# A change to a kernel

A Trainium2 kernel in Tile. Each change is traced through the code before it is run; then its result is given, and at the end why.

## The inputs

From the reference program:

~~~python
D_MODEL = 1024
BATCH = 1
SEQ = 256
DEPTH = 2
HEAD_DIM = 64
N_HEADS = D_MODEL // HEAD_DIM
N_SB_HEADS = N_HEADS // 2
N_MOBA_HEADS = N_HEADS - N_SB_HEADS
N_FOX_HEADS = N_HEADS
Q_BLOCK = 128
MOBA_BLOCK = 256
MOBA_TOPK = 3
ROPE_THETA = 10000.0
MEM_LEN = 256
XA_HEADS = 4
XA_HEAD_DIM = 64
XA_DIM = XA_HEADS * XA_HEAD_DIM
D_FF = 2816
CONV_WIDTH = 3
RMS_EPS = 1e-6
NEG_INF = -1e9
N_EVEN = (DEPTH + 1) // 2
N_ODD = DEPTH // 2
kernel_name = "hybrid_stickbreak_moba_fox_convffn"
_drawn_inputs = setup_inputs
def setup_inputs(seed: int = 0) -> dict:
    key = jax.random.key(seed)
    ks = jax.random.split(key, 24)
    nrm = lambda k, shape, s: jax.random.normal(k, shape, jnp.float32) * s
    D = D_MODEL
    positions = jnp.broadcast_to(jnp.arange(SEQ, dtype=jnp.int32)[None, :], (BATCH, SEQ))
    fox_b_f = (jnp.broadcast_to(jnp.linspace(1.0, 4.0, N_FOX_HEADS, dtype=jnp.float32), (N_ODD, N_FOX_HEADS))
               + nrm(ks[9], (N_ODD, N_FOX_HEADS), 0.1))
    return {
        "x": nrm(ks[0], (BATCH, SEQ, D), 1.0),
        "mem": nrm(ks[1], (BATCH, MEM_LEN, D), 1.0),
        "positions": positions,
        "norm_mix_g": 1.0 + nrm(ks[2], (DEPTH, D), 0.02),
        "norm_xa_g": 1.0 + nrm(ks[3], (DEPTH, D), 0.02),
        "norm_mem_g": 1.0 + nrm(ks[4], (DEPTH, D), 0.02),
        "norm_ffn_g": 1.0 + nrm(ks[5], (DEPTH, D), 0.02),
        "ab_w_in": nrm(ks[6], (N_EVEN, D, 3 * D), D ** -0.5),
        "ab_w_out": nrm(ks[7], (N_EVEN, D, D), D ** -0.5),
        "fox_w_in": nrm(ks[8], (N_ODD, D, 3 * D + N_FOX_HEADS), D ** -0.5),
        "fox_b_f": fox_b_f,
        "fox_w_out": nrm(ks[10], (N_ODD, D, D), D ** -0.5),
        "xa_w_q": nrm(ks[11], (DEPTH, D, XA_DIM), D ** -0.5),
        "xa_w_kv": nrm(ks[12], (DEPTH, D, 2 * XA_DIM), D ** -0.5),
        "xa_w_out": nrm(ks[13], (DEPTH, XA_DIM, D), XA_DIM ** -0.5),
        "ffn_w_up": nrm(ks[14], (DEPTH, D, 2 * D_FF), D ** -0.5),
        "ffn_conv_w": nrm(ks[15], (DEPTH, CONV_WIDTH, 2 * D_FF), CONV_WIDTH ** -0.5),
        "ffn_conv_b": nrm(ks[16], (DEPTH, 2 * D_FF), 0.02),
        "ffn_w_down": nrm(ks[17], (DEPTH, D_FF, D), D_FF ** -0.5),
        "final_norm_g": 1.0 + nrm(ks[18], (D,), 0.02),
    }
def setup_inputs(seed=0):
    import zlib
    import numpy as np
    out = dict(_drawn_inputs(seed))
    spreads = {}
    factors = {'norm_mix_g': 3.379,
     'norm_xa_g': 8.0,
     'norm_mem_g': 8.0,
     'norm_ffn_g': 2.732,
     'ffn_conv_b': 2.902,
     'final_norm_g': 2.9}
    for name, (base, spread) in spreads.items():
        noise = np.random.default_rng([zlib.crc32(name.encode()), seed]).standard_normal(out[name].shape)
        drawn = base * np.exp(spread * noise) if base else spread * noise
        out[name] = __import__('jax').numpy.asarray(drawn.astype(out[name].dtype))
    for name, factor in factors.items():
        out[name] = (out[name] * factor).astype(out[name].dtype)
    return out
~~~

## The kernel

This version passes the check below.

~~~python
from contextlib import ExitStack
import numpy as np
import concourse.bass as bass
import concourse.tile as tile
from concourse import mybir
from concourse._compat import with_exitstack
F32 = mybir.dt.float32
F32R = mybir.dt.float32r
BF16 = mybir.dt.bfloat16
I32 = mybir.dt.int32
AF = mybir.ActivationFunctionType
ALU = mybir.AluOpType
AX = mybir.AxisListType
P = 128
T = 256
D = 1024
KD = D // P
DH = 64
DFF = 2816
KF = DFF // P
BLK = 1024
EPS = 1e-6
SCALE = DH ** -0.5
MASKED = -1e30
G_MIX, G_XA, G_MEM, G_FFN, G_FIN = 0, 16, 32, 48, 64
C_CONV = 72
C_BF = C_CONV + 2 * 4 * 2 * KF
C_FREQ = C_BF + 1
N_SMALL = C_FREQ + 1
K_ID, K_TRI, K_NONE, K_ONE, K_ROT, K_MASK = 0, 128, 256, 384, 512, 640
N_CONST = 640 + 384
DOWN = ((0, 8), (8, 15), (15, 22))
TWO_PI = 6.283185307179586
MAGIC = 12582912.0
def _pieces():
    rest, out = TWO_PI, []
    for bits in (8, 8, 8, 24):
        e = int(np.floor(np.log2(rest)))
        q = 2.0 ** (e - bits + 1)
        c = float(np.floor(rest / q) * q)
        out.append(c)
        rest -= c
    return out
class Block:
    def __init__(self, hi, lo):
        self.hi = hi
        self.lo = lo
@with_exitstack
def trunk(ctx: ExitStack, tc: tile.TileContext, a: dict, out: bass.AP):
    nc = tc.nc
    pool = lambda name, bufs=1, **kw: ctx.enter_context(tc.tile_pool(name=name, bufs=bufs, **kw))
    cst = pool("cst")
    wraw = pool("wraw", 7)
    wsp = pool("wsp", 5)
    act = pool("act", 1)
    tmp = pool("tmp", 2)
    psA = pool("psA", 3, space=bass.MemoryType.PSUM)
    psS = pool("psS", 2, space=bass.MemoryType.PSUM)
    psT = pool("psT", 2, space=bass.MemoryType.PSUM)
    psM = pool("psM", 1, space=bass.MemoryType.PSUM)
    def bank(pl, tag, width=512):
        return pl.tile([P, 512], F32, tag=tag, name=tag)[:, :width]
    def block(src, cols=BLK):
        raw = wraw.tile([P, BLK], F32, tag="raw", name="raw")
        hi = wsp.tile([P, BLK], F32R, tag="whi", name="whi")
        lo = wsp.tile([P, BLK], F32R, tag="wlo", name="wlo")
        s = slice(0, cols)
        nc.sync.dma_start(raw[:, s], src)
        nc.scalar.activation(hi[:, s], raw[:, s], AF.Copy)
        nc.vector.tensor_sub(lo[:, s], raw[:, s], hi[:, s].bitcast(F32))
        return Block(hi, lo)
    xT = [act.tile([P, T], F32, tag=f"h{k}", name=f"h{k}") for k in range(KD)]
    for k in range(KD):
        nc.sync.dma_start(xT[k], a["x"][:, k * T:(k + 1) * T])
    small = cst.tile([P, N_SMALL], F32, name="small")
    nc.sync.dma_start(small, a["small"])
    const = cst.tile([P, N_CONST], F32, name="const")
    ident = const[:, K_ID:K_ID + P]
    tri = const[:, K_TRI:K_TRI + P]
    negones = const[:, K_NONE:K_NONE + P]
    ones = const[:, K_ONE:K_ONE + P]
    rot = const[:, K_ROT:K_ROT + P]
    cmask = const[:, K_MASK:K_MASK + 384]
    half = cst.tile([P, 2], F32, name="half")
    nc.gpsimd.memset(half, -0.5)
    def col(c):
        return small[:, c:c + 1]
    def split_ps(ps, hi, lo):
        nc.scalar.activation(hi, ps, AF.Copy)
        nc.vector.tensor_sub(lo, ps, hi.bitcast(F32))
    def split_scaled(src, g, hi, lo):
        nc.scalar.activation(hi, src, AF.Copy, scale=g)
        nc.vector.scalar_tensor_tensor(lo, src, g, hi.bitcast(F32), op0=ALU.mult, op1=ALU.subtract)
    class Stats:
        def __init__(self):
            self.acc = None
            self.n = 0
        def add(self, h):
            sq = tmp.tile([P, T], F32, tag="sq", name="sq", bufs=3)
            nc.scalar.activation(sq, h, AF.Square)
            self.n += 1
            if self.n == KD:
                self.last = sq
            elif self.acc is None:
                self.acc = sq
            else:
                nc.gpsimd.tensor_tensor(sq, sq, self.acc, op=ALU.add)
                self.acc = sq
        def finish(self, row=True, keep=""):
            ps = bank(psM, "misc")
            for t in range(2):
                s = slice(t * P, (t + 1) * P)
                nc.tensor.matmul(ps[:, 2 * t:2 * t + 1], self.acc[:, s], ones[:, 0:1], start=True, stop=False)
                nc.tensor.matmul(ps[:, 2 * t:2 * t + 1], self.last[:, s], ones[:, 0:1], start=False, stop=True)
            ms = tmp.tile([P, 2], F32, tag="ms", name="ms")
            nc.vector.tensor_scalar(ms, ps[:, 0:4:2], 1.0 / D, EPS, op0=ALU.mult, op1=ALU.add)
            r = act.tile([P, 2], F32, tag="rcol" + keep, name="rcol", bufs=1 if keep else 2)
            nc.gpsimd.tensor_tensor(r, ms, half, op=ALU.pow)
            dg = tmp.tile([P, T], F32, tag="diag", name="diag", bufs=1)
            for t in range(2):
                nc.vector.tensor_scalar(dg[:, t * P:(t + 1) * P], ident, r[:, t:t + 1], None, op0=ALU.mult)
            pb = bank(psM, "misc")
            nc.tensor.matmul(pb[:, :T], ones, dg, start=True, stop=True)
            rb = act.tile([P, T], F32, tag="rrow" + keep, name="rrow", bufs=1 if keep else 2)
            nc.scalar.copy(rb, pb[:, :T])
            return r, rb
    def normed(h, g0, tag, stats=None):
        hs, ls = [], []
        for k in range(KD):
            hi = act.tile([P, T], F32R, tag=tag + "h", name=tag + "h", bufs=NB[tag])
            lo = act.tile([P, T], F32R, tag=tag + "l", name=tag + "l", bufs=NB[tag])
            split_scaled(h[k], col(g0 + k), hi, lo)
            hs.append(hi)
            ls.append(lo)
        return hs, ls
    NB = {"x": 8, "g": 22}
    def proj(b, off, xs, k0=0, ps=None, first=True, last=True, m=P):
        xh, xl = xs
        ps = bank(psA, "acc", T) if ps is None else ps
        n = len(xh)
        for k in range(n):
            s = slice(off + k * m, off + k * m + m)
            nc.tensor.matmul(ps[:m], b.hi[:, s], xh[k], start=first and k == 0, stop=False)
            nc.tensor.matmul(ps[:m], b.hi[:, s], xl[k], start=False, stop=False)
            nc.tensor.matmul(ps[:m], b.lo[:, s], xh[k], start=False, stop=last and k == n - 1)
        return ps
    def proj_nat(bs, xs, t):
        xh, xl = xs
        ps = bank(psA, "acc", T)
        s = slice(t * P, (t + 1) * P)
        for k in range(KD):
            b = bs[k // 4]
            w = slice((k % 4) * T, (k % 4 + 1) * T)
            nc.tensor.matmul(ps, xh[k][:, s], b.hi[:, w], start=k == 0, stop=False)
            nc.tensor.matmul(ps, xh[k][:, s], b.lo[:, w], start=False, stop=False)
            nc.tensor.matmul(ps, xl[k][:, s], b.hi[:, w], start=False, stop=k == KD - 1)
        return ps
    def head_out(po, hb, v, vc, pt):
        nc.tensor.matmul(po[hb:hb + DH, 0:T], v[0][:, vc:vc + DH], pt[:, 0:T], start=True, stop=False)
        nc.tensor.matmul(po[hb:hb + DH, P:T], v[1][:, vc:vc + DH], pt[:, T:T + P], start=False, stop=True)
    def pair_split(po):
        oh = act.tile([P, T], F32R, tag="gh", name="oh", bufs=NB["g"])
        ol = act.tile([P, T], F32R, tag="gl", name="ol", bufs=NB["g"])
        split_ps(po, oh, ol)
        return oh, ol
    def stick_scores(q, k, hb):
        h = slice(hb, hb + DH)
        z = bank(psS, "sc", 384)
        nc.tensor.matmul(z[:, 0:T], k[h, 0:P], q[h, 0:T], start=True, stop=True)
        nc.tensor.matmul(z[:, T:384], k[h, P:T], q[h, P:T], start=False, stop=True, skip_group_check=True)
        e = tmp.tile([P, 384], F32, tag="s1", name="s1")
        nc.scalar.activation(e, z, AF.Abs)
        nc.scalar.activation(e, e, AF.Exp, scale=-1.0)
        nc.scalar.activation(e, e, AF.Ln, bias=1.0)
        sp = tmp.tile([P, 384], F32, tag="s2", name="s2")
        nc.vector.scalar_tensor_tensor(sp, z, 0.0, e, op0=ALU.max, op1=ALU.add)
        for c in (0, T):
            nc.gpsimd.affine_select(sp[:, c:c + P], sp[:, c:c + P], [[1, P]], ALU.is_gt, 0.0,
                                    base=0, channel_multiplier=-1)
        acc = dict(start=False, stop=True, skip_group_check=True)
        nc.tensor.matmul(z[:, 0:T], tri, sp[:, 0:T], **acc)
        nc.tensor.matmul(z[:, T:384], tri, sp[:, T:384], **acc)
        nc.tensor.matmul(z[:, P:T], negones, sp[:, T:384], **acc)
        pt = tmp.tile([P, 384], F32, tag="pt", name="pt", bufs=3)
        nc.scalar.activation(pt, z, AF.Exp)
        for c in (0, T):
            nc.gpsimd.affine_select(pt[:, c:c + P], pt[:, c:c + P], [[1, P]], ALU.is_gt, 0.0,
                                    base=0, channel_multiplier=-1)
        return pt
    def soft_scores(q, k, hb, decay=None):
        h = slice(hb, hb + DH)
        s = bank(psS, "sc", 384)
        for c, qs, n in ((P, slice(P, T), T), (0, slice(0, P), P)):
            d = s[:, c:c + n]
            nc.tensor.matmul(d, q[h, qs], k[h, 0:n], start=c > 0, stop=decay is None, skip_group_check=True)
            if decay is not None:
                nc.tensor.matmul(d, decay[0][:, qs], decay[1][:, 0:n], start=False, stop=True, skip_group_check=True)
        p = tmp.tile([P, 384], F32, tag="s1", name="s1")
        mx = tmp.tile([P, 2], F32, tag="mx", name="mx")
        sm = tmp.tile([P, 2], F32, tag="sm", name="sm")
        cut = (slice(0, P), slice(P, 384))
        for i, c in enumerate(cut):
            nc.vector.tensor_tensor_reduce(p[:, c], s[:, c], cmask[:, c], 1.0, -3.0e38, op0=ALU.add, op1=ALU.max,
                                           accum_out=mx[:, i:i + 1])
        nc.vector.tensor_scalar(mx, mx, -1.0, None, op0=ALU.mult)
        for i, c in enumerate(cut):
            nc.scalar.activation(p[:, c], p[:, c], AF.Exp, bias=mx[:, i:i + 1], accum_out=sm[:, i:i + 1])
        nc.vector.reciprocal(sm, sm)
        for i, c in enumerate(cut):
            nc.vector.tensor_scalar(p[:, c], p[:, c], sm[:, i:i + 1], None, op0=ALU.mult)
        ps = bank(psT, "tr", 384)
        for c in (0, P, T):
            nc.tensor.transpose(ps[:, c:c + P], p[:, c:c + P], ident)
        pt = tmp.tile([P, 384], F32, tag="pt", name="pt", bufs=3)
        nc.scalar.copy(pt, ps)
        return pt
    def rope_tables():
        pi = act.tile([P, T], I32, tag="gh", name="ropei", bufs=NB["g"])
        nc.sync.dma_start(pi, a["positions"].partition_broadcast(P))
        f = lambda n: act.tile([P, T], F32, tag="gh", name=n, bufs=NB["g"])
        ang, kk, kh, kp = f("ra"), f("rk"), f("rh"), f("rp")
        eng = nc.gpsimd
        eng.tensor_copy(ang, pi)
        eng.tensor_scalar(ang, ang, col(C_FREQ), None, op0=ALU.mult)
        c = _pieces()
        def reduce(parts):
            eng.tensor_scalar(kk, ang, 1.0 / TWO_PI, MAGIC, op0=ALU.mult, op1=ALU.add)
            eng.tensor_scalar(kk, kk, -MAGIC, None, op0=ALU.add)
            if parts:
                eng.tensor_scalar(kh, kk, MAGIC * 2048.0, -MAGIC * 2048.0, op0=ALU.add, op1=ALU.add)
                eng.tensor_tensor(kk, kk, kh, op=ALU.subtract)
            for i, ci in enumerate(c):
                for n in (kh, kk) if parts else (kk,):
                    eng.tensor_scalar(kp, n, ci, None, op0=ALU.mult)
                    eng.tensor_tensor(ang, ang, kp, op=ALU.subtract)
        reduce(True)
        reduce(False)
        pi_f = float(np.nextafter(np.float32(np.pi), np.float32(0)))
        eng.tensor_scalar(ang, ang, pi_f, -pi_f, op0=ALU.min, op1=ALU.max)
        sin = cst.tile([P, T], F32, name="sin")
        cos = cst.tile([P, T], F32, name="cos")
        nc.scalar.activation(sin, ang, AF.Sin)
        nc.scalar.activation(cos, ang, AF.Sin, scale=0.5)
        eng.tensor_tensor(cos, cos, cos, op=ALU.mult)
        eng.tensor_scalar(cos, cos, -2.0, 1.0, op0=ALU.mult, op1=ALU.add)
        return sin, cos
    def rope(x, sin, cos):
        ps = bank(psM, "misc", T)
        nc.tensor.matmul(ps, rot, x, start=True, stop=True)
        t = tmp.tile([P, T], F32, tag="rt", name="rt")
        nc.vector.tensor_mul(t, ps, sin)
        nc.gpsimd.tensor_tensor(x, x, cos, op=ALU.mult)
        nc.vector.tensor_add(x, x, t)
    def decay_rows(xs, rb):
        b = block(a["fox_f"], 8 * 16)
        ps = proj(b, 0, xs, m=16)
        f = lambda n: act.tile([P, T], F32, tag="gh", name=n, bufs=NB["g"])[:16]
        fb = lambda n: act.tile([P, 2 * T], BF16, tag="gl", name=n, bufs=NB["g"])[:16, :T]
        x, e, u, w = f("fx"), f("fe"), f("fu"), f("fw")
        nc.vector.tensor_mul(x, ps[:16], rb[:16])
        nc.vector.tensor_scalar(x, x, small[:16, C_BF:C_BF + 1], None, op0=ALU.add)
        nc.scalar.activation(e, x, AF.Abs)
        nc.scalar.activation(e, e, AF.Exp, scale=-1.0)
        nc.vector.tensor_scalar(u, e, 1.0, None, op0=ALU.add)
        nc.scalar.activation(w, u, AF.Ln)
        nc.vector.scalar_tensor_tensor(u, u, -1.0, e, op0=ALU.add, op1=ALU.subtract)
        nc.vector.tensor_sub(w, w, u)
        nc.vector.scalar_tensor_tensor(x, x, 0.0, w, op0=ALU.min, op1=ALU.subtract)
        one = f("fone")
        nc.vector.memset(one, 1.0)
        c = f("fc")
        nc.vector.tensor_tensor_scan(c, one, x, 0.0, op0=ALU.mult, op1=ALU.add)
        parts = []
        for i in range(3):
            p = fb(f"fp{i}")
            nc.vector.tensor_copy(p, c)
            if i < 2:
                nc.vector.tensor_sub(c, c, p)
            n = fb(f"fn{i}")
            nc.vector.tensor_scalar(n, p, -1.0, None, op0=ALU.mult)
            parts.append((p, n))
        ct = tmp.tile([P, 4, T], BF16, tag="ct", name="ct", bufs=1)
        cs = tmp.tile([P, 4, T], BF16, tag="cs", name="cs", bufs=1)
        nc.gpsimd.memset(ct, 1.0)
        nc.gpsimd.memset(cs, 1.0)
        for i, (p, n) in enumerate(parts):
            for g in range(4):
                nc.sync.dma_start(ct[32 * g + i:32 * g + i + 1], p[4 * g:4 * g + 4])
                nc.sync.dma_start(cs[32 * g + 3 + i:32 * g + 4 + i], n[4 * g:4 * g + 4])
        return lambda h: (ct[32 * (h // 4):32 * (h // 4) + 6, h % 4], cs[32 * (h // 4):32 * (h // 4) + 6, h % 4])
    def residual(h, j, ps, stats):
        nc.vector.tensor_add(h[j], ps, h[j])
        stats.add(h[j])
    def qkv_pair(w, xs, rb):
        res = []
        for i, nm in enumerate(("q", "k")):
            ps = proj(block(w[i]), 0, xs)
            x = tmp.tile([P, T], F32, tag=nm, name=nm, bufs=3)
            if nm == "q":
                nc.vector.scalar_tensor_tensor(x, ps, SCALE, rb, op0=ALU.mult, op1=ALU.mult)
            else:
                nc.vector.tensor_mul(x, ps, rb)
            res.append(x)
        return res
    def values(w, xs, rc, tag, bufs):
        v = []
        b = [block(w[0]), block(w[1])]
        for t in range(2):
            ps = proj_nat(b, xs, t)
            x = tmp.tile([P, T], F32, tag=tag, name=tag, bufs=bufs)
            nc.scalar.activation(x, ps, AF.Copy, scale=rc[:, t:t + 1])
            v.append(x)
        return v
    def mixer(h, stats, g0, w, w_out, layer, filler):
        xs = normed(h, g0, "x")
        r, rb = stats.finish()
        oh, ol = [], []
        if layer == 0:
            sincos = rope_tables()
        else:
            decay = decay_rows(xs, rb)
        for g in range(4):
            qk = [qkv_pair(w[6 * g:6 * g + 2], xs, rb)]
            v = values(w[6 * g + 2:6 * g + 4], xs, r, "v", 4)
            qk.append(qkv_pair(w[6 * g + 4:6 * g + 6], xs, rb))
            for pr in range(2):
                q, k = qk[pr]
                if layer == 0 and g >= 2:
                    rope(q, *sincos)
                    rope(k, *sincos)
                po = bank(psA, "acc", T)
                for hh in range(2):
                    if layer == 0 and g < 2:
                        pt = stick_scores(q, k, hh * DH)
                    elif layer == 0:
                        pt = soft_scores(q, k, hh * DH)
                    else:
                        pt = soft_scores(q, k, hh * DH, decay(4 * g + 2 * pr + hh))
                    head_out(po, hh * DH, v, (2 * pr + hh) * DH, pt)
                a_, b_ = pair_split(po)
                oh.append(a_)
                ol.append(b_)
        res = filler()
        st = Stats()
        for j in range(KD):
            residual(h, j, proj(block(w_out[j]), 0, (oh, ol)), st)
        return st, res
    def mem_keys(layer):
        xs = normed(memT, G_MEM + 8 * layer, "g")
        ks = []
        for i in range(2):
            ps = proj(block(a["xa_k"][layer, i]), 0, xs)
            x = tmp.tile([P, T], F32, tag="mk", name="mk", bufs=2)
            nc.vector.tensor_mul(x, ps, rbm)
            ks.append(x)
        return xs, ks
    def cross(h, stats, layer, memory):
        xs = normed(h, G_XA + 8 * layer, "x")
        r, rb = stats.finish()
        ms, ks = memory
        qs = []
        for i in range(2):
            ps = proj(block(a["xa_q"][layer, i]), 0, xs)
            x = tmp.tile([P, T], F32, tag="mq", name="mq", bufs=2)
            nc.vector.scalar_tensor_tensor(x, ps, SCALE, rb, op0=ALU.mult, op1=ALU.mult)
            qs.append(x)
        probs = []
        vals = None
        for hh in range(4):
            q, k, hb = qs[hh // 2], ks[hh // 2], (hh % 2) * DH
            hs = slice(hb, hb + DH)
            s = bank(psS, "sc")
            for t in range(2):
                nc.tensor.matmul(s[:, t * T:(t + 1) * T], q[hs, t * P:(t + 1) * P], k[hs], start=t == 0, stop=True,
                                 skip_group_check=True)
            mx = tmp.tile([P, 2], F32, tag="mx", name="mx")
            sm = tmp.tile([P, 2], F32, tag="sm", name="sm")
            nc.vector.tensor_reduce(mx, s.rearrange("p (t m) -> p t m", t=2), AX.X, ALU.max, negate=True)
            p = tmp.tile([P, 512], F32, tag="wide", name="xp", bufs=6)
            for t in range(2):
                c = slice(t * T, (t + 1) * T)
                nc.scalar.activation(p[:, c], s[:, c], AF.Exp, bias=mx[:, t:t + 1], accum_out=sm[:, t:t + 1])
            nc.vector.reciprocal(sm, sm)
            for t in range(2):
                c = slice(t * T, (t + 1) * T)
                nc.vector.tensor_scalar(p[:, c], p[:, c], sm[:, t:t + 1], None, op0=ALU.mult)
            ps = bank(psT, "tr")
            for t in range(2):
                for m in range(2):
                    nc.tensor.transpose(ps[:, m * T + t * P:m * T + (t + 1) * P],
                                        p[:, t * T + m * P:t * T + (m + 1) * P], ident)
            pt = tmp.tile([P, 512], F32, tag="wide", name="xpt", bufs=6)
            nc.scalar.copy(pt, ps)
            probs.append(pt)
        vals = values(a["xa_v"][layer], ms, rm, "mv", 2)
        oh, ol = [], []
        for pr in range(2):
            po = bank(psA, "acc", T)
            for hh in range(2):
                hb = hh * DH
                vc = (2 * pr + hh) * DH
                for m in range(2):
                    nc.tensor.matmul(po[hb:hb + DH], vals[m][:, vc:vc + DH],
                                     probs[2 * pr + hh][:, m * T:(m + 1) * T], start=m == 0, stop=m == 1)
            a_, b_ = pair_split(po)
            oh.append(a_)
            ol.append(b_)
        st = Stats()
        for j in range(KD):
            if j % 4 == 0:
                b = block(a["xa_o"][layer, j // 4])
            residual(h, j, proj(b, (j % 4) * 2 * P, (oh, ol)), st)
        return st
    def ffn(h, stats, layer):
        xs = normed(h, G_FFN + 8 * layer, "x")
        r, rb = stats.finish(row=True)
        gh, gl = [], []
        base = C_CONV + layer * 4 * 2 * KF
        for f in range(KF):
            u = tmp.tile([P, 2 * T], F32, tag="wide", name="u", bufs=6)
            c = tmp.tile([P, 2 * T], F32, tag="wide", name="c", bufs=6)
            for i in range(2):
                j = base + (i * KF + f) * 4
                o = i * T
                ps = proj(block(a["up"][layer, 2 * f + i]), 0, xs)
                nc.vector.tensor_mul(u[:, o:o + T], ps, rb)
                nc.scalar.activation(c[:, o:o + T], u[:, o:o + T], AF.Identity, scale=col(j + 2), bias=col(j + 3))
                for d in (1, 2):
                    nc.vector.scalar_tensor_tensor(c[:, o + d:o + T], u[:, o:o + T - d], col(j + 2 - d),
                                                   c[:, o + d:o + T], op0=ALU.mult, op1=ALU.add)
            gate, val = c[:, 0:T], c[:, T:2 * T]
            nc.scalar.activation(gate, gate, AF.Silu)
            nc.vector.tensor_mul(gate, gate, val)
            hi = act.tile([P, T], F32R, tag="gh", name="gh", bufs=NB["g"])
            lo = act.tile([P, T], F32R, tag="gl", name="gl", bufs=NB["g"])
            split_ps(gate, hi, lo)
            gh.append(hi)
            gl.append(lo)
        st = Stats()
        for j in range(KD):
            ps = None
            for i, (k0, k1) in enumerate(DOWN):
                b = block(a["down"][layer, j, :, k0 * P:k1 * P], (k1 - k0) * P)
                ps = proj(b, 0, (gh[k0:k1], gl[k0:k1]), ps=ps, first=i == 0, last=k1 == KF)
            residual(h, j, ps, st)
        return st
    st = Stats()
    for k in range(KD):
        st.add(xT[k])
    nc.sync.dma_start(const, a["const"])
    memT = []
    for k in range(KD):
        memT.append(cst.tile([P, T], F32, name=f"mem{k}"))
    def load_memory():
        ms = Stats()
        for k in range(KD):
            nc.sync.dma_start(memT[k], a["mem"][:, k * T:(k + 1) * T])
            ms.add(memT[k])
        return ms.finish(keep="m")
    h = xT
    rm = rbm = None
    for layer in range(2):
        def filler():
            nonlocal rm, rbm
            if layer == 0:
                rm, rbm = load_memory()
            return mem_keys(layer)
        w_in, w_out = (a["ab_in"], a["ab_out"]) if layer == 0 else (a["fox_in"], a["fox_out"])
        st, memory = mixer(h, st, G_MIX + 8 * layer, w_in, w_out, layer, filler)
        st = cross(h, st, layer, memory)
        st = ffn(h, st, layer)
    r, rb = st.finish()
    for k in range(KD):
        o = tmp.tile([P, 2 * T], F32, tag="wide", name="out", bufs=6)[:, :T]
        nc.vector.scalar_tensor_tensor(o, h[k], col(G_FIN + k), rb, op0=ALU.mult, op1=ALU.mult)
        nc.sync.dma_start(out[k * P:(k + 1) * P, :], o)
def _layout(inp):
    c = np.ascontiguousarray
    def kt(w):
        return w.reshape(w.shape[0] // P, P, w.shape[1]).transpose(1, 0, 2)
    def tiles(w, js):
        k = kt(w)
        return np.concatenate([k[:, :, j * P:(j + 1) * P].reshape(P, -1) for j in js], axis=1)
    def qkv(w):
        k = kt(w)
        out = []
        for g in range(4):
            out += [tiles(w, [j]) for j in (2 * g, KD + 2 * g)]
            out += [k[:, i:i + 4, 2 * D + g * T:2 * D + (g + 1) * T].reshape(P, -1) for i in (0, 4)]
            out += [tiles(w, [j]) for j in (2 * g + 1, KD + 2 * g + 1)]
        return c(np.stack(out))
    d = {}
    d["x"] = c(kt(inp["x"][0].T).reshape(P, -1))
    d["mem"] = c(kt(inp["mem"][0].T).reshape(P, -1))
    d["positions"] = c(inp["positions"][0])
    d["ab_in"] = qkv(inp["ab_w_in"][0])
    fox = inp["fox_w_in"][0]
    d["fox_in"] = qkv(fox[:, :3 * D])
    d["fox_f"] = c(kt(fox[:, 3 * D:]).reshape(P, -1))
    for n, w in (("ab_out", inp["ab_w_out"][0]), ("fox_out", inp["fox_w_out"][0])):
        d[n] = c(np.stack([tiles(w, [j]) for j in range(KD)]))
    st = lambda f, ws: c(np.stack([np.stack(f(w)) for w in ws]))
    d["xa_q"] = st(lambda w: [tiles(w, [j]) for j in range(2)], inp["xa_w_q"])
    d["xa_k"] = st(lambda w: [tiles(w, [j]) for j in range(2)], inp["xa_w_kv"])
    d["xa_v"] = st(lambda w: [kt(w[:, T:])[:, i:i + 4].reshape(P, -1) for i in (0, 4)], inp["xa_w_kv"])
    d["xa_o"] = st(lambda w: [tiles(w, range(i, i + 4)) for i in (0, 4)], inp["xa_w_out"])
    d["up"] = st(lambda w: [tiles(w, [i * KF + f]) for f in range(KF) for i in range(2)], inp["ffn_w_up"])
    d["down"] = st(lambda w: [tiles(w, [j]) for j in range(KD)], inp["ffn_w_down"])
    small = np.zeros((P, N_SMALL), np.float32)
    vec = lambda v: v.reshape(-1, P).T
    for base, n in ((G_MIX, "norm_mix_g"), (G_XA, "norm_xa_g"), (G_MEM, "norm_mem_g"), (G_FFN, "norm_ffn_g")):
        for l in range(2):
            small[:, base + 8 * l:base + 8 * l + 8] = vec(inp[n][l])
    small[:, G_FIN:G_FIN + 8] = vec(inp["final_norm_g"])
    for l in range(2):
        for i in range(4):
            v = inp["ffn_conv_w"][l, i] if i < 3 else inp["ffn_conv_b"][l]
            small[:, C_CONV + l * 8 * KF + i:C_CONV + (l + 1) * 8 * KF:4] = vec(v)
    small[:16, C_BF] = inp["fox_b_f"][0]
    freq = (10000.0 ** (-np.arange(DH // 2) / (DH // 2))).astype(np.float32)
    small[:, C_FREQ] = np.tile(freq, 4)
    d["small"] = small
    const = np.zeros((P, N_CONST), np.float32)
    i = np.arange(P)
    const[:, K_ID:K_ID + P] = np.eye(P)
    const[:, K_TRI:K_TRI + P] = np.where(i[:, None] >= i[None, :], -1.0, 0.0)
    const[:, K_NONE:K_NONE + P] = -1.0
    const[:, K_ONE:K_ONE + P] = 1.0
    for m in range(P):
        if m % DH < DH // 2:
            const[m + DH // 2, K_ROT + m] = -1.0
        else:
            const[m - DH // 2, K_ROT + m] = 1.0
    diag = np.where(i[:, None] >= i[None, :], 0.0, MASKED)
    const[:, K_MASK:K_MASK + P] = diag
    const[:, K_MASK + T:K_MASK + 384] = diag
    d["const"] = const
    return d
def kernel(**inputs):
    import concourse.bacc as bacc
    from concourse.bass_utils import run_bass_kernel_spmd
    inp = {k: np.asarray(v) for k, v in inputs.items()}
    arrays = _layout(inp)
    nc = bacc.Bacc("TRN2", target_bir_lowering=False, num_devices=1)
    aps = {n: nc.dram_tensor(n, v.shape, mybir.dt.from_np(v.dtype), kind="ExternalInput").ap()
           for n, v in arrays.items()}
    out = nc.dram_tensor("out", (D, T), F32, kind="ExternalOutput").ap()
    with tile.TileContext(nc) as tc:
        trunk(tc, aps, out)
    r = run_bass_kernel_spmd(nc, [arrays], core_ids=[0])
    return np.ascontiguousarray(r.results[0]["out"].T).reshape(1, T, D)
~~~

## The check

Each version is built for the chip and then run in the instruction-level simulator with its race detector on. The run must end, and the outputs must be finite and agree with the reference within bounds. A version can fail by a data race, a semaphore race, a deadlock, NaN or inf, wrong values, a read of memory that it has not written, or a refusal by the build. The simulator fills memory that was never written with NaN and refuses most reads of bytes that still belong to an earlier tile. Tile gives a tile its slot at its first write; tiles of one tag take their slots in the order in which the code first writes them, while other ready work may be reordered; a deadlock over slots is found when the kernel is built. The race detector takes semaphore waits and drains, with what follows from them, as order. Queue order serves between TensorE's matmuls and transposes, except in the row-tile case below; on another engine it does not order a compute instruction's write after an earlier compute instruction's read, whatever the distance. It also counts as data races, when nothing orders them, two engines on one PSUM bank and 32-partition quadrant, reads included; two matmuls from different row tiles of one tiling mode into one bank and quadrant; and two Pool instructions in which different Q7 cores both read or both write the same 16 partitions, the cores being counted from each operand's start partition. A wait on an engine's compute instruction covers its earlier compute instructions. Most reads of SBUF or PSUM bytes last written under another tensor's name are refused, padding included.

## Change 1, to the kernel above

~~~diff
--- before.py
+++ after.py
@@ -27,7 +27,7 @@
 C_BF = C_CONV + 2 * 4 * 2 * KF
 C_FREQ = C_BF + 1
 N_SMALL = C_FREQ + 1
-K_ID, K_TRI, K_NONE, K_ONE, K_ROT, K_MASK = 0, 128, 256, 384, 512, 640
+K_ID, K_ONE, K_TRI, K_NONE, K_ROT, K_MASK = 0, 128, 256, 384, 512, 640
 N_CONST = 640 + 384
 DOWN = ((0, 8), (8, 15), (15, 22))
 TWO_PI = 6.283185307179586
@@ -70,11 +70,12 @@
         nc.vector.tensor_sub(lo[:, s], raw[:, s], hi[:, s].bitcast(F32))
         return Block(hi, lo)
     xT = [act.tile([P, T], F32, tag=f"h{k}", name=f"h{k}") for k in range(KD)]
+    small = cst.tile([P, N_SMALL], F32, name="small")
+    nc.scalar.dma_start(small[:, :C_CONV], a["small"][:, :C_CONV])
     for k in range(KD):
         nc.sync.dma_start(xT[k], a["x"][:, k * T:(k + 1) * T])
-    small = cst.tile([P, N_SMALL], F32, name="small")
-    nc.sync.dma_start(small, a["small"])
     const = cst.tile([P, N_CONST], F32, name="const")
+    nc.sync.dma_start(const[:, :T], a["const"][:, :T])
     ident = const[:, K_ID:K_ID + P]
     tri = const[:, K_TRI:K_TRI + P]
     negones = const[:, K_NONE:K_NONE + P]
@@ -95,7 +96,7 @@
         def __init__(self):
             self.acc = None
             self.n = 0
-        def add(self, h):
+        def add(self, h, eng=nc.gpsimd):
             sq = tmp.tile([P, T], F32, tag="sq", name="sq", bufs=3)
             nc.scalar.activation(sq, h, AF.Square)
             self.n += 1
@@ -104,7 +105,7 @@
             elif self.acc is None:
                 self.acc = sq
             else:
-                nc.gpsimd.tensor_tensor(sq, sq, self.acc, op=ALU.add)
+                eng.tensor_tensor(sq, sq, self.acc, op=ALU.add)
                 self.acc = sq
         def finish(self, row=True, keep=""):
             ps = bank(psM, "misc")
@@ -315,12 +316,17 @@
         xs = normed(h, g0, "x")
         r, rb = stats.finish()
         oh, ol = [], []
-        if layer == 0:
-            sincos = rope_tables()
-        else:
+        if layer == 1:
             decay = decay_rows(xs, rb)
         for g in range(4):
+            if layer == 0 and g == 1:
+                sincos = rope_tables()
+                nc.scalar.preload_act_table_set("natural_log_exp_and_others")
             qk = [qkv_pair(w[6 * g:6 * g + 2], xs, rb)]
+            if layer == 0 and g == 0:
+                nc.sync.dma_start(const[:, T:], a["const"][:, T:])
+                nc.sync.dma_start(small[:, C_CONV:], a["small"][:, C_CONV:])
+                nc.scalar.preload_act_table_set("natural_log_exp_and_others")
             v = values(w[6 * g + 2:6 * g + 4], xs, r, "v", 4)
             qk.append(qkv_pair(w[6 * g + 4:6 * g + 6], xs, rb))
             for pr in range(2):
@@ -446,8 +452,7 @@
         return st
     st = Stats()
     for k in range(KD):
-        st.add(xT[k])
-    nc.sync.dma_start(const, a["const"])
+        st.add(xT[k], nc.vector)
     memT = []
     for k in range(KD):
         memT.append(cst.tile([P, T], F32, name=f"mem{k}"))
~~~

### Trace

1. Hunks, in order.
 - Constant offsets: K_ONE goes to 128, K_TRI to 256, K_NONE to 384; K_ID, K_ROT and K_MASK stay.
 - `small`: columns 0..71 are loaded first on the scalar queue. `const`: columns 0..255 are loaded early on the sync queue.
 - `Stats.add` gets a parameter `eng`, default `nc.gpsimd`; the tag `sq` keeps 3 slots.
 - `mixer`: `rope_tables()` moves from before the loop to g == 1 and touches tag `gh`, `sin` and `cos`. The rest of `const` and `small` is loaded at g == 0. `preload_act_table_set` is called twice.
 - Final hunk: the eight first adds go to `nc.vector`, and the whole `const` load is removed.

2. Do the host and device agree on the new offsets? `_layout` fills `const[:, K_ID:...]`, `K_TRI`, `K_NONE`, `K_ONE`, `K_ROT` and `K_MASK` by name. The ranges are 0..127 identity, 128..255 ones, 256..383 tri, 384..511 minus ones, 512..639 rot and 640..1023 mask. They are disjoint and cover all 1024 columns. The trunk slices by the same names, so nothing is swapped.

3. Who writes `const` before each read? `const[:, :T]` covers 0..255, which is exactly ident and ones. The first reads are in `stats.finish()` of mixer layer 0: `ones[:, 0:1]` at column 128, `ident`, then the full `ones`. All lie below 256, and the load precedes them in the code. Columns 256..1023 are written by `nc.sync.dma_start(const[:, T:], ...)` after the first `qkv_pair` of g == 0. `qkv_pair` calls only `block` and `proj`, which read no constants. `tri` and `negones` are first read in `stick_scores` at g == 0, pr == 0, later in the code. `rot` and `cmask` are first read at g == 2. Each read sees an earlier write under the same tensor name, and Tile derives the wait from it.

4. Who writes `small`? N_SMALL is 72 + 352 + 2 = 426. The first load covers 0..71, and the G_ groups end at G_FIN + 7 = 71. `normed` for G_MIX reads 0..7. Columns 72..425 come at g == 0. C_FREQ = 425 is first read in `rope_tables` at g == 1, after that load. C_BF = 424 is read in layer 1 as `small[:16, C_BF:C_BF + 1]`, and the conv columns first in `ffn` of layer 0. With `rope_tables` left ahead of the loop, column 425 would have been unwritten; the move to g == 1 is what keeps it sound.

5. Can the second loads race with readers of the first parts? Columns 256 and up are disjoint from 0..255, and 72 and up from 0..71. Even if Tile tracked the tile as a whole, it would only add waits, those on earlier readers among them. Those readers, `finish` and `normed`, need nothing from this DMA, so no cycle forms. The DMA from ACT is a plain copy without cast, legal on HWDGE by the Trainium skill's DMA page.

6. Vector adds. Default arguments are evaluated in the class body, where `nc` is a closure name already bound; `st.add(xT[k], nc.vector)` binds the engine. k=0: sq0 becomes acc. k=1: sq1 = sq1 + sq0. k=2: sq2 = sq2 + sq1. k=3 takes slot 0, whose last reader is the k=1 add, so the ScalarE Square waits on VectorE. k=6: acc = sq6. k=7: `self.n == KD`, so sq7 is `last`. Only two tiles are live at `finish`, within 3 slots. Both inputs are fp32 in SBUF at partition 0, so one quadrant and a legal VectorE operation. The read of the previous VectorE result is a same-engine dependency that the Trainium skill's VectorE page says needs a wait; these are tile accesses, and Tile emits that wait.

7. Slots of `gh` (22) in layer 0. Before, the five rope tiles were first. Now g=0 writes oh 1..2, rope takes 3..7, and g=1..3 take 8..13. `mem_keys` writes 8 hi tiles, 14..21. `cross` writes 22 and 23. Does tile 23 wait on something that waits on it? The freed slot may be a rope tile, or oh 1, whose last reader is the output projection. That projection precedes `cross` in code and needs no later gh tile. Rope tiles end at `activation(cos, ang, ...)`, earlier still. `gl` counts 8 + 8 + 2 = 18, unchanged. `ffn` then writes 22 tiles; the memory tiles are last read in `values`, and the cross tiles in the `xa_o` projection, both before `ffn`. Layer 1 takes 6 + 8 + 8 = 22 as before. No slot cycle.

8. Queues around the moved rope. On sync, `pi` needs a free gh slot, and 20 are unused then. Its Pool chain needs `pi` and column 425, loaded ahead. The later affine_selects on Pool may wait behind it, but the chain waits on no score tile. ScalarE `Sin` reads `ang` and then feeds `cos` on Pool; neither depends on g=1 scores. All Pool operands start at partition 0 and span 128, so core k always serves the same 16 partitions. Outside `rope_tables`, `sin` and `cos` are first read by `rope(q, *sincos)` at g == 2; `sincos` is bound at g == 1.

9. `preload_act_table_set("natural_log_exp_and_others")`. The set name is the one the Trainium skill's ScalarE page gives, holding exp and ln. Could a preload leave `Sin`, or a later Square, Silu or Copy, with the wrong table? That page says a back-end pass puts a load before every activation needing one. The method's own body is not printed, so its existence and its handling in Tile rest on unseen builder code; it carries no tensor operand and so cannot create a memory race.

10. Space: no tile grows or is added. The tiles in `cst` and all tag widths are identical, so no sum is needed. PSUM tags and matmul flags are untouched.

11. Weighing. The memory changes close everywhere. The riskiest new access is `col(C_FREQ)` at column 425, closed by `nc.sync.dma_start(small[:, C_CONV:], ...)` at g == 0 ahead of `rope_tables` at g == 1. The residue is the unprinted preload method, which could at worst bring a build refusal. The forecast is a pass.

Verdict before the run: it passes the check (chance of passing: 90 in 100).

### Result

The version passed the check.

## Why change 1 passed

A near version read memory that it had not written, or went out of bounds:

~~~text
RuntimeError: Attempt to read data for sbuf tensor const_100 (id: 15) accessed memory that's uninitialized
~~~

From that version to this one:

~~~diff
--- before.py
+++ after.py
@@ -28,5 +28,5 @@
 C_FREQ = C_BF + 1
 N_SMALL = C_FREQ + 1
-K_ID, K_TRI, K_NONE, K_ONE, K_ROT, K_MASK = 0, 128, 256, 384, 512, 640
+K_ID, K_ONE, K_TRI, K_NONE, K_ROT, K_MASK = 0, 128, 256, 384, 512, 640
 N_CONST = 640 + 384
 DOWN = ((0, 8), (8, 15), (15, 22))
@@ -76,4 +76,5 @@
         nc.sync.dma_start(xT[k], a["x"][:, k * T:(k + 1) * T])
     const = cst.tile([P, N_CONST], F32, name="const")
+    nc.sync.dma_start(const[:, :T], a["const"][:, :T])
     ident = const[:, K_ID:K_ID + P]
     tri = const[:, K_TRI:K_TRI + P]
@@ -324,5 +325,5 @@
             qk = [qkv_pair(w[6 * g:6 * g + 2], xs, rb)]
             if layer == 0 and g == 0:
-                nc.sync.dma_start(const, a["const"])
+                nc.sync.dma_start(const[:, T:], a["const"][:, T:])
                 nc.sync.dma_start(small[:, C_CONV:], a["small"][:, C_CONV:])
                 nc.scalar.preload_act_table_set("natural_log_exp_and_others")
~~~

The easiest break is in `finish()` of the first mixer. It reads `ones[:, 0:1]`, then `ident`, then all of `ones`, and it runs before the g == 0 body that issues the later `const` load. The line that keeps this right is `nc.sync.dma_start(const[:, :T], a["const"][:, :T])`. T is 256, so it writes columns 0..255. The new offsets `K_ID, K_ONE` = 0, 128 put exactly `ident` and `ones` there, and `_layout` uses the same names.

The near version had no early load, kept `K_ONE` at 384 and issued `nc.sync.dma_start(const, a["const"])` only after the first `qkv_pair`. The simulator then refused a read of `const_100` as uninitialized. The message names no instruction; likely it was the first `ones` matmul in `finish()`. With the early load alone and the old offsets, columns 384..511 would still have been unwritten at that read (not run).

The remainder, `const[:, T:]`, comes at g == 0 ahead of `stick_scores`, the first user of `tri` and `negones`. `small[:, C_CONV:]` comes at g == 0 too, ahead of `rope_tables()` at g == 1, which reads column 425.

The deciding rule, that bytes must be written before they are read, comes from the check and the message.

The trace in hindsight. The forecast was right. Step 3 decided it: it places the first reads of `const` in `finish()`, below column 256, after the early load. Step 4 does the same for `small`, and its 72, 424, 425 and 426 recount correctly.

One false step. Step 1: "the eight first adds go to `nc.vector`"; eight `st.add` calls pass it, but the first and last issue no addition, so six do. Step 6 names both exceptions.

Step 7's layer 0 slot counts hold: 2, 5, 6, 8 and 2 tiles make 23. Its layer 1 sum, "6 + 8 + 8 = 22", leaves out the two `gh` tiles that `cross` writes there, so layer 1 writes 24 before `ffn`; the change does not alter that count.

Step 9 rested on the unprinted `preload_act_table_set`. The result settles that the build accepts it and that the simulated values agree; it does not settle the table loads on a chip.

To carry over. When a constant table's load is split or delayed, list each slice's first reader in code order and check that its columns, under the new offsets, lie inside a load issued before it.
